# A change to a kernel

A Trainium2 kernel in raw Bass. Each change is traced through the code before it is run; then its result is given, and at the end why.

## The inputs

From the reference program:

~~~python
D_MODEL = 1024
BATCH = 1
SEQ = 512
DEPTH = 2
DEC_BATCH = 8
DEC_SEQ = 1
PAST_LEN = 256
PAGE_SIZE = 128
EPS = 1e-6
D_CONV = D_MODEL // 2
CONV_W = 3
D_CHUNK = D_MODEL // 2
N_CHUNK_HEADS = 4
CHUNK_HD = D_CHUNK // N_CHUNK_HEADS
CHUNK = 128
HEAD_DIM = 64
N_HEADS = D_MODEL // HEAD_DIM
N_KV = 4
HPG = N_HEADS // N_KV
CMP_BLOCK = 32
CMP_STRIDE = 16
SEL_BLOCK = 64
TOP_N = 16
WINDOW = 512
QBLOCK = 128
ROPE_THETA = 10000.0
SCALE = HEAD_DIM ** -0.5
NEG_INF = -1e30
FORCE_BONUS = 1e4
D_FF = ((8 * D_MODEL + 2) // 3 + 255) // 256 * 256
kernel_name = "hybrid_conv_chunkmlp_nsa_decoder_step"
_drawn_inputs = setup_inputs
def setup_inputs(seed: int = 0) -> dict:
    key = jax.random.key(seed)
    ks = jax.random.split(key, 24)
    f32 = jnp.float32
    def nrm(k, shape, scale):
        return jax.random.normal(k, shape, f32) * scale
    n_pages = PAST_LEN // PAGE_SIZE
    n_used = DEC_BATCH * n_pages
    n_phys = n_used + max(1, n_used // 4)
    page_table = jax.random.permutation(ks[0], n_phys)[:n_used].reshape(DEC_BATCH, n_pages).astype(jnp.int32)
    win_buf = min(WINDOW, PAST_LEN)
    in1_cols = N_HEADS * HEAD_DIM + 6 * N_KV * HEAD_DIM + 3 * N_HEADS
    return {
        "x_prompt": nrm(ks[1], (BATCH, SEQ, D_MODEL), 1.0),
        "x_sample": nrm(ks[2], (DEC_BATCH, DEC_SEQ, D_MODEL), 1.0),
        "state_conv": nrm(ks[3], (DEC_BATCH, CONV_W - 1, D_CONV), 1.0),
        "cache_kv": nrm(ks[4], (n_phys, PAGE_SIZE, 4, N_KV, HEAD_DIM), 1.0),
        "cache_win": nrm(ks[5], (DEC_BATCH, win_buf, 2, N_KV, HEAD_DIM), 1.0),
        "page_table": page_table,
        "norm_mix": 1.0 + nrm(ks[6], (DEPTH, D_MODEL), 0.05),
        "norm_ffn": 1.0 + nrm(ks[7], (DEPTH, D_MODEL), 0.05),
        "norm_final": 1.0 + nrm(ks[8], (D_MODEL,), 0.05),
        "w_in0": nrm(ks[9], (D_MODEL, 3 * D_CONV + 2 * D_CHUNK), D_MODEL ** -0.5),
        "conv_w": nrm(ks[10], (CONV_W, D_CONV), CONV_W ** -0.5),
        "norm_v": 1.0 + nrm(ks[11], (D_CHUNK,), 0.05),
        "w_spatial": nrm(ks[12], (N_CHUNK_HEADS, CHUNK, CHUNK), CHUNK ** -0.5),
        "b_spatial": 1.0 + nrm(ks[13], (N_CHUNK_HEADS, CHUNK), 0.1),
        "w_out0": nrm(ks[14], (D_CONV + D_CHUNK, D_MODEL), (D_CONV + D_CHUNK) ** -0.5),
        "w_in1": nrm(ks[15], (D_MODEL, in1_cols), D_MODEL ** -0.5),
        "pe_cmp": nrm(ks[16], (2, CMP_BLOCK, HEAD_DIM), 0.1),
        "w_cmp": nrm(ks[17], (2, CMP_BLOCK, HEAD_DIM, HEAD_DIM), (CMP_BLOCK * HEAD_DIM) ** -0.5),
        "w_out1": nrm(ks[18], (N_HEADS * HEAD_DIM, D_MODEL), (N_HEADS * HEAD_DIM) ** -0.5),
        "w_ffn_in": nrm(ks[19], (DEPTH, D_MODEL, 2 * D_FF), D_MODEL ** -0.5),
        "w_ffn_out": nrm(ks[20], (DEPTH, D_FF, D_MODEL), D_FF ** -0.5),
    }
def setup_inputs(seed=0):
    import zlib
    import numpy as np
    out = dict(_drawn_inputs(seed))
    spreads = {}
    factors = {}
    for name, (base, spread) in spreads.items():
        noise = np.random.default_rng([zlib.crc32(name.encode()), seed]).standard_normal(out[name].shape)
        drawn = base * np.exp(spread * noise) if base else spread * noise
        out[name] = jnp.asarray(drawn.astype(out[name].dtype))
    for name, factor in factors.items():
        out[name] = (out[name] * factor).astype(out[name].dtype)
    return out
~~~

## The kernel

This version passes the check below. Parts that the changes do not touch are left out, as marked.

~~~python
from contextlib import ExitStack, contextmanager
import concourse.bass as bass
import numpy as np
from concourse import mybir
F32, F32R, BF16, I32 = mybir.dt.float32, mybir.dt.float32r, mybir.dt.bfloat16, mybir.dt.int32
ALU, ACT, AX = mybir.AluOpType, mybir.ActivationFunctionType, mybir.AxisListType
P = 128
D = 1024
SEQ, NS = 512, 8
T = SEQ + NS
HALF = T // 2
KD = D // P
DC = 512
FT = DC // P
FF = 2816
KF = FF // P
# ... lines 17 to 26 left out
SLOT = 2048
KA, NB = 6, 8
PHASES = [("in0", 10, 20), ("out0", 4, 8), ("up0", 0, 44), ("down0", 4, 24),
          ("in1", 7, 13), ("inq", 4, 8), ("out1", 4, 8), ("up1", 0, 44), ("down1", 4, 24)]
S0, U0 = {}, {}
_s = _u = 0
for _n, _a, _b in PHASES:
    S0[_n], U0[_n] = _s, _u
# ... lines 35 to 44 left out
ORDER = [n for n, _, _ in PHASES]
def raw_of(name, j):
    b = (S0[name] + j) % 2
    slots = dict((n, k) for n, k, _ in PHASES)[name]
    if j < slots:
        return RAW0[name][b] + RAW[name] * (j // 2 + 1)
    nxt = ORDER[ORDER.index(name) + 1]
# ... lines 52 to 89 left out
LATE = KF - 4
# ... lines 91 to 119 left out
for _l in range(2):
    UP.append(Seg(f"up{_l}", _l, KF, (KF + NB) * _l, (7 * KF + 6 * NB) * _l, 0, UP_HOME, 7, (0, 1),
                  {o: U0[f"out{_l}"] + (6 if h < 4 else 8) for o, h in UP_HOME.items()}))
    _t = U0[f"down{_l}"]
    DOWN.append(Seg(f"down{_l}", _l, NB, (KF + NB) * _l + KF, (7 * KF + 6 * NB) * _l + 7 * KF, 4, DOWN_HOME, 6, (1, 0),
                    {o: _t + (0 if h in (3, 7) else 6 if h < 4 else 8) for o, h in DOWN_HOME.items()}))
# ... lines 126 to 134 stand in the diff
        return self.n if self.term is None else self.term + self.n
@contextmanager
def loop(eng, trips, per):
    with eng.Fori(0, trips) as t:
        first = {}
        for c, k in per:
# ... lines 141 to 148 left out
def program(nc, a, out):
    ctx = ExitStack()
    with ctx:
# ... lines 152 to 175 left out
        H = new("H", [P, KD, 2, T], F32R)
        g_at = lay[0]
        G = new("G", [P, KF, 2, T], F32R)
        wr_at = lay[0]
        WR = new("WR", [P, 2, SLOT])
        wh_at = lay[0]
        WH = new("WH", [P, 2, SLOT], F32R)
        WL = new("WL", [P, 2, SLOT], F32R)
# ... lines 184 to 192 left out
        TA = new("TA", [P, 2, T])
# ... lines 194 to 210 left out
        PG = ctx.enter_context(nc.psum_tensor("PG", [P, 2, 2, 512], F32))
        M = ctx.enter_context(nc.psum_tensor("M", [P, 4, 512], F32))
        def sem(name):
            return ctx.enter_context(nc.semaphore(name))
# ... lines 215 to 233 left out
        VN = [KVO[0:NS, 512 * b + 768:512 * b + 1024] for b in range(2)]
        CVS = at("CVS", [P, 2, P], F32, tmp_at + size([P, N_CA], F32) + 768 + size([P, QT, 48], F32))
        PTAB = at("PTAB", [1, 16], I32, s_end - 64)
        COS, SIN = CA[:, C_COS:C_COS + T], CA[:, C_SIN:C_SIN + T]
        FB = at("FB", [P, 3, 4, HALF], F32R, 2176)
        X1 = at("X1", [P, HALF], F32, 2176 + 3 * 4 * HALF * 4)
# ... lines 240 to 245 stand in the diff
        lo_at = wh_at + 2 * SLOT * 4 + (S0["out1"] + 1) % 2 * SLOT * 4
        hi_at = wh_at + (S0["out1"] + 1) % 2 * SLOT * 4
        def slots(name, places):
            return [at(f"{name}{n}", [P, 2, 256], F32, o) for n, o in enumerate(places)]
        def tiles(*which):
            return [s_at + t * T * 4 for t in which]
# ... lines 252 to 269 left out
        w_split = Count(sem("w_split"))
        tile_done = Count(sem("tile_done"))
        tile_out = Count(sem("tile_out"))
        h_ready = Count(sem("h_ready"))
        g_ready = Count(sem("g_ready"))
        a_hi = Count(sem("a_hi"))
# ... lines 276 to 283 left out
        t_gate = Count(sem("t_gate"))
        a_ghi = Count(sem("a_ghi"))
# ... lines 286 to 292 left out
        vec = Count(sem("vec"))
# ... lines 294 to 348 left out
        t_raw, t_hi, ta_ok, tb_ok, d_lo = (Count(sem(n)) for n in ("t_raw", "t_hi", "ta_ok", "tb_ok", "d_lo"))
        piece_hi, piece_lo = Count(sem("piece_hi")), Count(sem("piece_lo"))
# ... lines 351 to 379 left out
        def slot_free(sp, s):
            sp.wait_ge(w_split.sem, s + 1)
# ... lines 382 to 390 left out
        def sp_down(sp, l):
            sg, up, w = DOWN[l], UP[l], wdn[l]
            for j in range(4):
                s = S0[sg.name] + j
                if j < 2:
                    sp.wait_ge(u_lo.sem, up.lo_no[KF - 2 + j, "A22"])
# ... lines 397 to 400 left out
            for p in range(NB):
                if p < 2:
                    slot_free(sp, sg.slot + p)
                else:
                    sp.wait_ge(u_lo.sem, sg.lo_no[p - 2, "A12"])
# ... lines 406 to 410 left out
        def gemm_tile(pe, src, k0, nk, b, first_col, step, par, first, last, ready=None, between=None,
                      order=None, every=2, pieces=None):
            for at_k, kk in enumerate(order or range(nk)):
                if ready is not None:
                    pe.wait_ge(ready[0].sem, ready[1] + k0 + at_k + 1)
                if pieces is not None:
                    pe.wait_ge(piece_lo.sem, pieces[kk // 2])
                c = kk * step + first_col
                wh, wl = WH[:, b, c:c + P], WL[:, b, c:c + P]
                for hf, n, w in ((0, 0, wh), (0, 1, wh), (1, 0, wh), (1, 1, wh), (0, 2, wl), (1, 2, wl)):
                    cols = slice(hf * HALF, (hf + 1) * HALF)
                    x = src[:, k0 + kk, 1 if n == 1 else 0, cols]
                    mm = pe.matmul(PG[:, par, hf, 0:HALF], w, x, start=(first and at_k == 0 and n == 0),
                                   stop=(last and at_k == nk - 1 and n == 2))
# ... lines 425 to 445 stand in the diff
                body(trips, 0, 1, 1)
        def down_pair(c, q):
            return KA + 8 * c + 2 * q
        LEFT, RIGHT = slice(0, HALF), slice(HALF, T)
        def pe_down(pe, l):
            name = f"down{l}"
            pe.wait_ge(g_ready.sem, G0[name] + KA)
            for m in range(KD):
                s, u = S0[name] + m // 2, U0[name] + m
                if m:
                    pe.wait_ge(w_split.sem, s + 3)
                pe.wait_ge(tile_out.sem, u + 1)
                if m < 2:
                    pe.wait_ge(t_gate.sem, KF * (l + 1) - 1 + m)
# ... lines 460 to 465 stand in the diff
            else:
                pe.wait_ge(x_sum.sem, 15)
            for hf in range(2):
                mm = pe.matmul(M[:, hf, 0:HALF], ONES, ACC[:, hf * HALF:(hf + 1) * HALF], start=True, stop=True)
            st_done.on(mm)
# ... lines 471 to 487 left out
        def piece_low(pool, b, h):
            pool.wait_ge(piece_hi.sem, piece_lo.n + 1)
            cols = slice(h * 512, (h + 1) * 512)
            piece_lo.on(pool.tensor_tensor(WL[:, b, cols], WR[:, b, cols], WH[:, b, cols].bitcast(F32), ALU.subtract))
        DOWN_PIECES, IN1_PIECES = (1, 3, 2), (4, 5, 7, 6)
# ... lines 493 to 505 left out
        def res_dve(dve, i, m, gcol, par, done):
            r = m + 8 * i
            if i < 4:
                dve.wait_ge(a_hi.sem, m + 4 * i + 1)
                dve.wait_ge(*done)
# ... lines 511 to 528 left out
        def dve_project(dve, name, trips, tail=False, first=0):
            def drain(m, c):
                dve.wait_ge(tile_done.sem, m + U0[name] + 1)
# ... lines 532 to 535 left out
            if tail:
                drain(4 * trips, 0)
# ... lines 538 to 551 left out
        def wait_product(eng, sg, p, op):
            if op in ("A12", "S4"):
                eng.wait_ge(tile_done.sem, sg.tile + 2 * p + (1 if op == "A12" else 2))
            else:
                eng.wait_ge(u_prod.sem, sg.prod_no[p, op])
        def wait_home(eng, sg, p, op):
            if p:
                wait_product(eng, sg, p - 1, op)
            else:
                eng.wait_ge(tile_done.sem, sg.early[op])
# ... lines 562 to 564 left out
        def x_part(sg, p, name, n, q):
            if sg in DOWN:
                c = p // 4
                e = down_pair(c, q)
                if name == "B22":
                    return G[:, e + 1, n, RIGHT]
                if name in ("T4", "B21"):
                    h = int(name == "B21")
                    return G[:, e + 1, h, LEFT] if n else HB[:, 4 + 2 * c + h, q, :]
                if n:
# ... lines 575 to 581 stand in the diff
                return FB[:, {"B21": 0, "B22": 1, "B11": 2}[name], q, :]
            if name == "B11":
                return BL[:, q, :]
            return G[:, LATE + 2 * (name == "B22") + q // 2, 0, q % 2 * HALF:(q % 2 + 1) * HALF]
        def act_copy(act, sg, p, name):
            wait_raw(act, sg, p)
            if name == "A12":
                act.wait_ge(u_sum.sem, sg.sum_no[p, "S3"])
            elif p:
                act.wait_ge(u_sum.sem, sg.sum_no[p - 1, "S4" if name == "A21" else "S2"])
                if sg in DOWN and name == "A22":
                    act.wait_ge(d_lo.sem, NB * sg.l + p)
            plain(act)
            u_copy.on(act.activation(four(M[:, 1 if name == "A22" else 0, :]), quarter(sg, p, name), ACT.Copy))
        def act_high(act, sg, p, op):
            if op[0] == "S":
                act.wait_ge(u_sum.sem, sg.sum_no[p, op])
                src = four(sum_at(sg, p, op))
            else:
                wait_raw(act, sg, p)
                src = quarter(sg, p, op)
            wait_home(act, sg, p, op)
            plain(act)
            u_hi.on(act.activation(four(home(WH, sg, op)), src, ACT.Copy))
# ... lines 606 to 615 left out
        def dve_sum(dve, sg, p, op):
            c0 = 3 * (sg.base + p)
            if op in ("S1", "S3"):
# ... lines 619 to 624 left out
                if op == "S1":
                    ins = dve.tensor_tensor(four(sum_at(sg, p, op)), four(M[:, 0, :]), quarter(sg, p, "A22"), ALU.add)
                else:
                    if p == 1:
                        dve.wait_ge(tile_done.sem, sg.tile)
                    ins = dve.tensor_tensor(four(sum_at(sg, p, op)), quarter(sg, p, "A11"), four(M[:, 0, :]), ALU.subtract)
            elif op == "S2":
# ... lines 632 to 635 left out
                elif sg in DOWN:
                    dve.wait_ge(u_lo.sem, UP[sg.l].lo_no[KF - 1, "S2"])
                ins = dve.tensor_tensor(sum_at(sg, p, op), M[:, 1, :], sum_at(sg, p, "S3"), ALU.subtract)
            else:
# ... lines 640 to 642 left out
                ins = dve.tensor_tensor(sum_at(sg, p, op), M[:, 0, :], sum_at(sg, p, "S2"), ALU.subtract)
# ... lines 644 to 652 left out
        def act_out_blocks(act, l):
            name, i, gcol = f"out{l}", 2 * l + 1, G_FFN[l]
            for m in range(KD):
# ... lines 656 to 659 left out
                if m == 6:
                    act.wait_ge(tile_done.sem, U0[name] + 6)
# ... lines 662 to 670 left out
                act.wait_ge(tile_out.sem, m + U0[name] + 3)
# ... lines 672 to 693 left out
        def dve_out_blocks(dve, l):
            name, i = f"out{l}", 2 * l + 1
            for m in range(KD):
                q, hf = m // 2, TA[:, m % 2, :]
# ... lines 698 to 700 left out
                dve.wait_ge(tile_done.sem, m + U0[name] + 1)
# ... lines 702 to 713 left out
                def low(name):
                    dst, high = x_part(UP[l], 0, name, 1, q), x_part(UP[l], 0, name, 0, q).bitcast(F32)
                    src = TB[:, 0:HALF] if name == "T1" else hf[:, HALF:T] if name == "B22" else hf[:, 0:HALF]
                    return dve.tensor_tensor(dst, src, high, ALU.subtract)
# ... lines 718 to 740 left out
        def pe_blocks(pe, sg):
            l, down = sg.l, sg in DOWN
            def product(p, op, qs=range(4)):
                par, other = sg.par(p), OTHER[op]
                bank = M[:, 2, 0:HALF] if op in ("S2", "S3", "A22") else PG[:, par, int(op in ("S1", "S4")), 0:HALF]
                wh, wl = home(WH, sg, op), home(WL, sg, op)
                for q in qs:
                    if down and p % 4 == 0 and other == "B22":
                        pe.wait_ge(g_ready.sem, G0[f"down{l}"] + down_pair(p // 4, q) + 2)
                    elif down and p % 4 == 0:
                        n = 2 if other in ("T4", "B21") else 1
# ... lines 752 to 758 stand in the diff
                        mm = pe.matmul(bank, w[:, q * P:(q + 1) * P], x_part(sg, p, other, n, q),
                                       start=op in ("A11", "S1", "S2") and q == 0 and n == 0 and w is wh,
                                       stop=op in ("A12", "A22", "S4") and q == 3 and w is wl,
                                       skip_group_check=True)
                if q == 3:
                    (tile_done if op in ("A12", "S4") else u_prod).on(mm)
            for p, op in sg.pe_seq:
# ... lines 766 to 769 left out
                if op == "A11":
                    if p < 2:
                        pe.wait_ge(tile_out.sem, sg.tile + 1 + p)
                    elif down:
                        pe.wait_ge(tile_out.sem, sg.tile + 2 * p)
                    elif p - 2 < LATE:
                        pe.wait_ge(g_ready.sem, G0[f"down{l}"] + p - 1)
                    else:
                        pe.wait_ge(t_gate.sem, KF * l + p - 1)
                if op == "S2" and p:
                    pe.wait_ge(tile_out.sem, sg.tile + 2 * p + 1)
                if op == "A12":
                    pe.wait_ge(u_first.sem, sg.base + p + 1)
                if op in ("S3", "A22", "S4"):
                    pe.wait_ge(u_add.sem, 4 * (sg.base + p) + {"S3": 1, "A22": 2, "S4": 3}[op])
                if (p, op) == (0, "S2") and not down:
                    product(p, op, range(3))
                elif (p, op) == (0, "A12") and not down:
                    product(p, op, range(3))
                    pe.wait_ge(u_sum.sem, sg.sum_no[0, "S4"])
# ... lines 790 to 799 left out
        def block_sums(dve, sg):
# ... lines 801 to 807 left out
            def u3(p):
# ... lines 809 to 811 left out
                wait_product(dve, sg, p, "S1")
# ... lines 813 to 816 left out
            def high_right(p):
                wait_product(dve, sg, p, "S4")
                return dve.tensor_tensor(turn(p)[2], turn(p)[2], U2, ALU.add)
            return u2, u3, low_left, high_right
        def dve_up(dve, l):
# ... lines 822 to 825 left out
            def rstd(hf):
# ... lines 827 to 829 left out
                if hf:
                    dve.wait_ge(vec.sem, vec.now)
# ... lines 832 to 838 left out
            def gate_rows(p):
                tile_out.on(high_right(p))
                dve.wait_ge(tile_out.sem, tile_out.now)
                u_scaled.on(dve.tensor_tensor(both(p), both(p), halves(RSTD[:, :]), ALU.mult))
            def gate(p):
                dve.wait_ge(a_silu.sem, KF * l + p + 1)
                dve.wait_ge(tile_out.sem, tile_out.now)
                dst = both(p) if p < LATE else halves(GR[:, p, 1, :])
# ... lines 847 to 853 stand in the diff
                elif p % 2 == 0:
                    g_ready.on(dve.tensor_tensor(GR[:, p, 0, RIGHT], GR[:, p, 1, RIGHT], src[:, 0, :], ALU.subtract))
# ... lines 856 to 863 stand in the diff
            for p in range(KF + 1):
                if p:
                    u3(p - 1)
                    if p == 1:
                        dve_sum(dve, sg, p, "S3")
# ... lines 869 to 887 left out
        def act_up(act, l):
# ... lines 889 to 891 left out
            def silu(p):
                act.wait_ge(u_scaled.sem, KF * l + p + 1)
                plain(act)
                a_silu.on(act.activation(both(p), both(p), ACT.Silu))
            def g_high(p):
                src = both(p)
                act.wait_ge(t_gate.sem, KF * l + p + 1)
# ... lines 899 to 906 left out
            for p in range(KF):
                nxt = p + 1 < KF
# ... lines 909 to 933 left out
            for op in ("A11", "S1", "S2"):
                wait_product(act, sg, KF - 1, op)
                split_piece(act, b, sg.home[op])
            act.sem_inc(w_hi.sem, 1)
            silu(KF - 1)
        def pool_up(pool, l):
            sg = UP[l]
            for p, op in sg.lo_seq:
                pool_low(pool, sg, p, op)
            for op in ("A11", "S1", "S2"):
# ... lines 944 to 1001 stand in the diff
            dve_sum(dve, sg, 0, "S2")
            drain(6)
            dve_sum(dve, sg, 0, "S4")
            drain(7)
            def h_low(m):
                if l == 0:
                    dve.wait_ge(a_hi.sem, m + 8 * 2 - 7)
                    dve.wait_ge(tile_out.sem, sg.tile + NB + m + 3)
# ... lines 1010 to 1012 left out
            def add_rows(p):
# ... lines 1014 to 1018 left out
                dve.wait_ge(vec.sem, vec.now)
# ... lines 1020 to 1048 left out
        def act_down(act, l):
            sg, name = DOWN[l], f"down{l}"
            def slot(j):
                split_hi(act, (S0[name] + j) % 2, raw_of(name, j), (tile_done, U0[name] + 2 * (j - 1)), KA * 256)
            def high(c, q):
                e, h = down_pair(c, q), 4 + 2 * c
                act.wait_ge(t_raw.sem, 8 * l + 4 * c + q + 1)
# ... lines 1056 to 1084 stand in the diff
            high(1, 2)
            high(1, 3)
            act_copy(act, sg, 0, "A21")
            act_copy(act, sg, 0, "A22")
            act_high(act, sg, 0, "A11")
            act_high(act, sg, 0, "S1")
# ... lines 1091 to 1094 left out
            for p in range(NB):
                nxt = p + 1 < NB
                if p:
                    act_high(act, sg, p, "S3")
                    act_copy(act, sg, p, "A12")
                    act_high(act, sg, p, "S2")
                act_first(act, sg, p)
# ... lines 1102 to 1118 stand in the diff
                for op in ("S1", "S2", "A11", "S3"):
                    wait_product(act, sg, NB - 1, op)
                    split_piece(act, b, sg.home[op])
                act.sem_inc(w_hi.sem, 1)
            for x in range(2):
                res(NB - 1, x)
        def pool_down(pool, l, split_lo):
# ... lines 1126 to 1137 stand in the diff
                pool.wait_ge(acc_ok.sem, 9 * (i - 1) + m + 1)
# ... lines 1139 to 1153 stand in the diff
                pool.wait_ge(piece_lo.sem, piece_lo.n)
                pool.sem_inc(w_split.sem, 1)
            for m in range(6, KD):
                add_square(m)
        def sp_up(sp, l):
            w, sg = wup[l], UP[l]
# ... lines 1160 to 1169 left out
        STEPS = [(gp, i, jp, br) for gp in range(2) for two in ((3, 0), (2, 1)) for jp in range(2) for br in range(2)
# ... lines 1171 to 1210 left out
        def drains(eng, mine, q, copies, after=()):
# ... lines 1212 to 1216 left out
            for dst, src in copies:
                ins = eng.activation(dst, src, ACT.Copy) if mine else eng.tensor_copy(dst, src)
# ... lines 1219 to 1245 left out
        def sp_layer1(sp):
            for j in range(2):
                sp.wait_ge(u_lo.sem, DOWN[0].lo_no[NB - 2 + j, "A12"])
# ... lines 1249 to 1258 left out
            sp.wait_ge(g_ready.sem, 8 + KF)
            sp.wait_ge(tile_done.sem, U0["in1"])
# ... lines 1261 to 1320 left out
            sp.wait_ge(tile_done.sem, U0["out1"])
# ... lines 1322 to 1344 left out
        def swap_keys(sp, r):
            sp.wait_ge(tile_out.sem, U0["in1"] + ROPE_K[r] - 8 + 3)
            swap_rows(sp, P0[:, 4 + r, :], P0[:, ROPE_K[r], :], d_swk[r])
        def swap_rows(sp, dst, src, done):
            for x in range(4):
                sp.dma_start(dst[32 * x:32 * x + 32, :], src[32 * (x ^ 1):32 * (x ^ 1) + 32, :]).then_inc(done, 16)
        def swap_queries(sp, m):
            sp.wait_ge(tile_out.sem, U0["inq"] + m + 3)
# ... lines 1353 to 1355 left out
        def load_compress(sp, kv):
            if kv:
                sp.wait_ge(tile_done.sem, U0["inq"] + 6)
# ... lines 1359 to 1381 left out
        def pool_layer1(pool, split_lo):
# ... lines 1383 to 1386 left out
            pool.wait_ge(tile_done.sem, U0["in1"])
# ... lines 1388 to 1392 left out
            pool.wait_ge(tile_done.sem, U0["out1"])
# ... lines 1394 to 1399 left out
            pool.wait_ge(w_split.sem, 2 + S0["out1"] + 1)
# ... lines 1401 to 1412 left out
        def rope_keys(dve, r):
# ... lines 1414 to 1418 left out
            dve.wait_ge(vec.sem, vec.now)
# ... lines 1420 to 1492 left out
        def pe_attention(pe):
# ... lines 1494 to 1584 left out
            for hu in range(len(STEPS) + 1):
                now, late = banks(hu) if hu < len(STEPS) else [], banks(hu - 1) if hu else []
                if hu >= 9 and FIRST[hu - 1]:
                    pe.wait_ge(o_out.sem, 2 * (hu // 8) - 1 if hu % 8 == 1 else 2 * (hu // 8))
                def products():
                    for q, kt in late[-1:] * (hu > 0 and FIRST[hu - 1]) + late[0:len(late) - (hu > 0 and FIRST[hu - 1])]:
                        pv(hu - 1, q, kt)
# ... lines 1592 to 1610 left out
        def out1_half(pe, c, hf, ready=None):
# ... lines 1612 to 1744 left out
        def dve_attention(dve):
            NB, SUM, F = (ST8[:, 8 * n:8 * n + 8] for n in (1, 2, 3))
# ... lines 1747 to 1879 left out
        def dve_samples(dve, chain):
            def soft_in(n):
                MXS, NBS, _, _ = smp_stats(n)
# ... lines 1883 to 1889 left out
            def gate(n):
                _, _, SMS, FS = smp_stats(n)
# ... lines 1892 to 1963 left out
        def act_attention(act):
# ... lines 1965 to 1983 left out
            NB, SUM, F = (ST8[:, 8 * n:8 * n + 8] for n in (1, 2, 3))
# ... lines 1985 to 2020 left out
            def exp_s(n):
                _, NBS, SMS, _ = smp_stats(n)
# ... lines 2023 to 2047 left out
        FINAL = [(0, 0, M[:, 0]), (1, 0, M[:, 1]), (2, 0, M[:, 2]), (3, 0, PG[:, 0, 0]), (0, 1, PG[:, 0, 1]),
# ... lines 2049 to 2051 left out
        def pe_final(pe):
            def turn(k):
                i, hf, bank = FINAL[k]
# ... lines 2055 to 2057 left out
                if k >= 2:
                    pe.wait_ge(tile_out.sem, DOWN[1].tile + 2 * NB + (1 if k == 2 else 2))
                pe.wait_ge(a_hi.sem, 8 * 2 + (8 if hf else 4))
# ... lines 2061 to 2072 left out
        def fin_out(k):
            i, hf, bank = FINAL[k]
# ... lines 2075 to 2097 left out
        def _(sp):
# ... lines 2099 to 2136 left out
            for k, (i, hf, _) in enumerate(FINAL):
                fin_wait(sp, k)
                if i < QT:
                    sp.dma_start(out[0][0, i * P:(i + 1) * P, hf * 512:(hf + 1) * 512],
                                 YO[:, i, hf * 512:(hf + 1) * 512]).then_inc(d_out, 16)
                else:
                    sp.dma_start(out[1][:, 0, hf * 512:(hf + 1) * 512], YS[:, hf * 512:(hf + 1) * 512]).then_inc(d_out, 16)
# ... lines 2144 to 2146 left out
        def _(pool):
            pool.sem_inc(w_split.sem, 2)
# ... lines 2149 to 2157 left out
            def split_lo(s, b, width=SLOT):
                pool.wait_ge(w_hi.sem, s + 1)
                for c in range(0, width, 512):
                    cols = slice(c, min(c + 512, width))
                    low = pool.tensor_tensor(WL[:, b, cols], WR[:, b, cols], WH[:, b, cols].bitcast(F32), ALU.subtract)
# ... lines 2163 to 2183 left out
        def _(pe):
# ... lines 2185 to 2251 left out
            for u in range(20):
# ... lines 2253 to 2257 left out
                if u % 2 == 0:
                    pe.wait_ge(w_split.sem, u // 2 + 3)
                pe.wait_ge(tile_out.sem, u + 1)
                tile_done.on(gemm_tile(pe, H, 0, KD, u // 2 % 2, u % 2 * P, 256, u % 2, True, True,
                                       (h_ready, 0) if u == 0 else None, between))
                between()
# ... lines 2264 to 2270 stand in the diff
            pe_blocks(pe, UP[1])
            pe_down(pe, 1)
            pe_final(pe)
        @block.scalar
        def _(act):
            def x_square(n):
                act.wait_ge(t_drain.sem, n + 1)
                kk, cols = ((slice(n % 2 * 4, n % 2 * 4 + 4), slice(n // 2 * P, (n // 2 + 1) * P)) if n < 8 else
# ... lines 2279 to 2288 left out
            def gelu_v(x):
                act.wait_ge(tile_out.sem, x + 3)
# ... lines 2291 to 2296 left out
            def gelu_u(x):
                act.wait_ge(tile_out.sem, 4 + x + 3)
                u = P0[:, 12 + FO[x], :]
                ug_ok.on(act.activation(u, u, ACT.Gelu_apprx_tanh))
            def y_high(k):
                if k < FT:
                    act.wait_ge(y_ok.sem, k + 1)
                else:
                    act.wait_ge(tile_out.sem, 16 + k - FT + 3)
# ... lines 2306 to 2344 left out
        def _(dve):
            dve.sem_inc(tile_out.sem, 2)
# ... lines 2347 to 2350 left out
            for i in range(QT):
                for hf in range(2):
                    n = 2 * i + hf
                    t_drain.on(take(n, XT[:, 4 * hf:4 * hf + 4, i * P:(i + 1) * P],
                                    M[:, n % 4, :].rearrange("p (k t) -> p k t", k=4)))
            t_drain.on(take(8, XT[:, :, SEQ:T], M[:, 0, 0:64].rearrange("p (k n) -> p k n", k=KD)))
            t_drain.on(take(9, GAINS[:, :], M[:, 1, 0:N_GAIN]))
            dve.wait_ge(t_drain.sem, 10)
            for m in range(KD):
                dve.wait_ge(a_hi.sem, m + 1)
# ... lines 2361 to 2364 left out
            def in0_out(u):
                dve.wait_ge(tile_done.sem, u + 1)
# ... lines 2367 to 2375 left out
            def v_norm():
                dve.wait_ge(stdv_ok.sem, 1)
                vec.on(dve.reciprocal(ACV[:, :], ACV[:, :]))
                dve.wait_ge(vec.sem, vec.now)
# ... lines 2380 to 2390 left out
            def chunk_y(x):
# ... lines 2392 to 2400 left out
                dve.wait_ge(vec.sem, vec.now)
# ... lines 2402 to 2404 left out
            def conv(x):
                f = FO[x]
                z, co = P0[:, 8 + f, :], P0[:, 4 + f, :]
                dve.wait_ge(tile_out.sem, tile_out.now)
# ... lines 2409 to 2413 left out
                def mac(dst, src, j):
                    dve.wait_ge(vec.sem, vec.now)
# ... lines 2416 to 2422 left out
                dve.wait_ge(vec.sem, vec.now)
                vec.on(dve.tensor_tensor(co, co, RSTD[:, :], ALU.mult))
            def conv_y(x):
                dve.wait_ge(tile_done.sem, 16 + x + 1)
                dve.wait_ge(vec.sem, vec.now)
                tile_out.on(dve.tensor_tensor(halves(TG[:, x % 2, :]), sets(x % 2), halves(P0[:, 4 + FO[x], :]), ALU.mult))
                dve.wait_ge(tile_out.sem, tile_out.now)
# ... lines 2430 to 2485 left out
~~~

## The check

Each version is built for the chip and then run in the instruction-level simulator with its race detector on. The run must end, and the outputs must be finite and agree with the reference within bounds. A version can fail by a data race, a semaphore race, a deadlock, NaN or inf, wrong values, a read of memory that it has not written, or a refusal by the build. The simulator fills memory that was never written with NaN and refuses most reads of bytes that still belong to an earlier tile.

## Change 1, to the kernel above

~~~diff
--- before.py
+++ after.py
@@ -126,9 +126,9 @@
 class Count:
     def __init__(self, sem):
         self.sem, self.n, self.term = sem, 0, None
-    def on(self, ins):
-        ins.then_inc(self.sem, 1)
-        self.n += 1
+    def on(self, ins, n=1):
+        ins.then_inc(self.sem, n)
+        self.n += n
         return ins
     @property
     def now(self):
@@ -240,6 +240,7 @@
         assert 2176 + 13 * HALF * 4 <= sw_at + 2 * T * 4
         HB = at("HB", [P, 8, 4, HALF], F32R, h_at)
         HBR, GR = at("HBR", [P, 8, 4, HALF], F32, h_at), at("GR", [P, KF, 2, T], F32, g_at)
+        G4, GR4 = (x[:, :, :, :].rearrange("p k n (h c) -> p k (n h) c", h=2) for x in (G, GR))
         WHR, WLR = (at(n, [P, 2, SLOT], F32, wh_at + x * 2 * SLOT * 4) for x, n in enumerate(("WHR", "WLR")))
         BL = at("BL", [P, 4, HALF], F32R, sq_at)
         S2T = at("S2T", [P, 512], F32, tmp_end - 2048)
@@ -425,21 +426,22 @@
                 if between is not None and at_k % every == every - 1 and at_k < nk - 1:
                     between()
             return mm
-        def pe_wide(pe, name, src, trips, ready, tail=False, stat=None, order=None, pieces=None):
-            def body(t, j0, slots, tiles_of, stat=None, ready=None, pieces=None):
+        def pe_wide(pe, name, src, trips, ready, tail=False, stat=None, order=None, first_slot=None):
+            def body(t, j0, slots, tiles_of, stat=None, ready=None):
                 for j in range(j0, j0 + slots):
                     s, b = t * 2 + S0[name] + j, (S0[name] + j) % 2
-                    if j or pieces is None:
-                        pe.wait_ge(w_split.sem, s + 3)
+                    if j == 0 and first_slot is not None:
+                        first_slot(pe)
+                        continue
+                    pe.wait_ge(w_split.sem, s + 3)
                     for c in range(tiles_of):
                         u, par = t * 4 + U0[name] + 2 * j + c, (U0[name] + c) % 2
                         pe.wait_ge(tile_out.sem, u + 1)
                         tile_done.on(gemm_tile(pe, src, 0, KD, b, c * P, 256, par, True, True,
-                                               ready if j == j0 and c == 0 else None, order=order,
-                                               pieces=pieces if j == 0 and c == 0 else None))
+                                               ready if j == j0 and c == 0 else None, order=order))
                         if stat is not None and j == j0 and c == 0:
                             pe_stat(pe, stat)
-            body(0, 0, 2, 2, stat, ready, pieces)
+            body(0, 0, 2, 2, stat, ready)
             with loop(pe, trips - 1, [(tile_done, 4)]) as t:
                 body(t, 2, 2, 2)
             if tail:
@@ -460,6 +462,30 @@
                 tile_done.on(gemm_tile(pe, G, 0, KA, s % 2, m % 2 * P, 256, u % 2, True, True,
                                        pieces=[7 * l + x for x in DOWN_PIECES] if m == 0 else None))
             pe_blocks(pe, DOWN[l])
+        def in1_first(pe):
+            b, u = S0["in1"] % 2, U0["in1"]
+            def products(c, kk, n):
+                w = (WL if n == 1 else WH)[:, b, kk * 256 + c * P:kk * 256 + (c + 1) * P]
+                for hf in range(2):
+                    mm = pe.matmul(PG[:, (u + c) % 2, hf, 0:HALF], w, H[:, kk, n // 2, hf * HALF:(hf + 1) * HALF],
+                                   start=kk == 0 and n == 0, stop=kk == KD - 1 and n == 2)
+                if kk == KD - 1 and n == 2:
+                    tile_done.on(mm)
+            for h in range(2):
+                for c in range(2):
+                    pe.wait_ge(tile_out.sem, u + c + 1)
+                    for kk in range(4 * h, 4 * h + 4):
+                        if c == 0:
+                            pe.wait_ge(piece_lo.sem, IN1_PIECES[kk // 2])
+                            pe.wait_ge(a_hi.sem, kk + 9)
+                        products(c, kk, 0)
+                        products(c, kk, 1)
+                if h == 0:
+                    pe_stat(pe, 2)
+            for c in range(2):
+                for kk in range(KD):
+                    pe.wait_ge(h_ready.sem, kk + 9)
+                    products(c, kk, 2)
         def pe_stat(pe, i):
             if i:
                 pe.wait_ge(acc_ok.sem, 9 * i)
@@ -575,7 +601,7 @@
                     return G[:, e, int(name in ("B11", "T3")), LEFT if name in ("T2", "B11") else RIGHT]
                 if c == 0:
                     return HB[:, {"T2": 0, "T1": 1, "B11": 2, "T3": 3}[name], q, :]
-                return BL[:, q, :] if name == "B11" else FB[:, {"T1": 0, "T3": 1, "T2": 2}[name], q, :]
+                return BL[:, q, :] if name == "T3" else FB[:, {"T2": 0, "T1": 1, "B11": 2}[name], q, :]
             if name[0] == "T":
                 return HB[:, int(name[1]) - 1 + 4 * n, q, :]
             if n == 0:
@@ -752,7 +778,7 @@
                         if p and q < 2:
                             pe.wait_ge(ta_ok.sem, 4 * l + 2 * q + n)
                         else:
-                            pe.wait_ge(tb_ok.sem, 12 * l + (4 if p else 0) + 2 * q + n)
+                            pe.wait_ge(tb_ok.sem, 8 * l + (2 * q if p else q // 2 * 2) + n)
                     if p == 0 and not down:
                         pe.wait_ge(b_ok.sem, 16 * l + 4 * q + {"B11": 1, "T1": 2, "B21": 3, "B22": 3}.get(other, 4))
                     for n, w in ((0, wh), (1, wh), (0, wl)):
@@ -847,7 +873,7 @@
                 t_gate.on(dve.tensor_tensor(dst, both(p), halves(TB[:, :]), ALU.mult))
             def g_low(p):
                 src = both(p)
-                dve.wait_ge(a_ghi.sem, (KF - 2) * l + p + 1)
+                dve.wait_ge(a_ghi.sem, (LATE + 1) * l + p + 1)
                 dve.wait_ge(t_gate.sem, t_gate.now)
                 if p < KA:
                     g_ready.on(dve.tensor_tensor(halves(G[:, p, 1, :]), src, halves(G[:, p, 0, :].bitcast(F32)), ALU.subtract))
@@ -856,8 +882,8 @@
                 else:
                     e = p - 1
                     dve.wait_ge(g_ready.sem, g_ready.now)
-                    vec.on(dve.tensor_tensor(GR[:, e, 0, LEFT], src[:, 1, :], GR[:, e, 0, RIGHT], ALU.subtract))
-                    vec.on(dve.tensor_tensor(GR[:, e, 1, RIGHT], src[:, 1, :], GR[:, e, 1, RIGHT], ALU.subtract))
+                    vec.on(dve.tensor_tensor(GR4[:, e, 0:4:3, :], src[:, 1, :].unsqueeze(1).to_broadcast([P, 2, HALF]),
+                                             GR4[:, e, 1:4:2, :], ALU.subtract))
                     dve.wait_ge(vec.sem, vec.now)
                     t_raw.on(dve.tensor_tensor(GR[:, p, 0, LEFT], src[:, 0, :], GR[:, e, 0, LEFT], ALU.subtract))
                     g_ready.on(dve.tensor_tensor(G[:, p, 1, RIGHT], src[:, 1, :], G[:, p, 0, RIGHT].bitcast(F32), ALU.subtract))
@@ -944,58 +970,62 @@
                 piece_low(pool, S0[f"down{l}"] % 2, sg.home[op])
             pool.wait_ge(piece_lo.sem, piece_lo.n)
             pool.sem_inc(w_split.sem, 1)
-        def even_low(eng, done, c, q):
-            e = down_pair(c, q)
-            if c == 0:
-                done.on(eng.tensor_tensor(fours(G, e), fours(GR, e), HB[:, 0:4, q, :].bitcast(F32), ALU.subtract))
-            else:
-                eng.tensor_tensor(G[:, e, :, RIGHT], GR[:, e, :, RIGHT], FB[:, 0:2, q, :].bitcast(F32), ALU.subtract)
-                eng.tensor_tensor(G[:, e, 0, LEFT], GR[:, e, 0, LEFT], FB[:, 2, q, :].bitcast(F32), ALU.subtract)
-                done.on(eng.tensor_tensor(G[:, e, 1, LEFT], GR[:, e, 1, LEFT], BL[:, q, :].bitcast(F32), ALU.subtract))
-        def odd_low(eng, done, c, q):
-            o, h = down_pair(c, q) + 1, 4 + 2 * c
-            done.on(eng.tensor_tensor(G[:, o, :, LEFT], GR[:, o, :, LEFT], HB[:, h:h + 2, q, :].bitcast(F32), ALU.subtract))
-        def fours(x, e):
-            return x[:, e, :, :].rearrange("p n (h c) -> p (n h) c", h=2)
+        def even_low(eng, done, q):
+            e = down_pair(1, q)
+            eng.tensor_tensor(G4[:, e, 0:3, :], GR4[:, e, 0:3, :], FB[:, 0:3, q, :].bitcast(F32), ALU.subtract)
+            done.on(eng.tensor_tensor(G4[:, e, 3, :], GR4[:, e, 3, :], BL[:, q, :].bitcast(F32), ALU.subtract))
+        def odd_low(eng, done, q):
+            o = down_pair(1, q) + 1
+            done.on(eng.tensor_tensor(G4[:, o, 0:4:2, :], GR4[:, o, 0:4:2, :], HBR[:, 6:8, q, :], ALU.subtract))
         def dve_down(dve, l):
             sg, name = DOWN[l], f"down{l}"
             u2, u3, low_left, high_right = block_sums(dve, sg)
-            def late(q):
-                e = down_pair(1, q)
-                o = e + 1
+            def late_13():
                 dve.wait_ge(tile_done.sem, U0[name])
                 dve.wait_ge(t_gate.sem, t_gate.now)
-                g_ready.on(dve.tensor_tensor(GR[:, e, 0, RIGHT], GR[:, e, 1, RIGHT], GR[:, e, 1, LEFT], ALU.subtract))
-                dve.wait_ge(g_ready.sem, g_ready.now)
-                vec.on(dve.tensor_tensor(GR[:, e, 0, LEFT], GR[:, o, 1, RIGHT], GR[:, e, 0, RIGHT], ALU.subtract))
-                vec.on(dve.tensor_tensor(GR[:, e, 1, RIGHT], GR[:, o, 1, RIGHT], GR[:, e, 1, RIGHT], ALU.subtract))
+                e, o = GR4[:, LATE:KF:2], GR4[:, LATE + 1:KF:2]
+                vec.on(dve.tensor_tensor(e[:, :, 1, :], e[:, :, 3, :], e[:, :, 2, :], ALU.subtract))
                 dve.wait_ge(vec.sem, vec.now)
-                t_raw.on(dve.tensor_tensor(GR[:, o, 0, LEFT], GR[:, o, 1, LEFT], GR[:, e, 0, LEFT], ALU.subtract))
-                dve.wait_ge(a_ghi.sem, (KF - 2) * l + LATE + q - 1)
-                g_ready.on(dve.tensor_tensor(G[:, o, 1, RIGHT], GR[:, o, 1, RIGHT], G[:, o, 0, RIGHT].bitcast(F32), ALU.subtract))
-            def low(c, q):
-                e, n = down_pair(c, q), 8 * l + 4 * c + q
+                vec.on(dve.tensor_tensor(e[:, :, 0:4:3, :], o[:, :, 3, :].unsqueeze(2).to_broadcast([P, 2, 2, HALF]),
+                                         e[:, :, 1:4:2, :], ALU.subtract))
+            def late_4():
+                e, o = GR4[:, LATE:KF:2], GR4[:, LATE + 1:KF:2]
+                dve.wait_ge(vec.sem, vec.now)
+                t_raw.on(dve.tensor_tensor(o[:, :, 0, :], o[:, :, 2, :], e[:, :, 0, :], ALU.subtract), 2)
+                dve.wait_ge(a_ghi.sem, (LATE + 1) * (l + 1))
+                g_ready.on(dve.tensor_tensor(G4[:, LATE + 1:KF:2, 3, :], o[:, :, 3, :], o[:, :, 1, :], ALU.subtract), KF - LATE)
+            def low_even(q):
+                e = slice(KA + 2 * q, KA + 2 * q + 4, 2)
+                dve.wait_ge(t_hi.sem, 2 * (8 * l + q + 1) + 1)
+                tb_ok.on(dve.tensor_tensor(G4[:, e], GR4[:, e], HBR[:, 0:4, q:q + 2, :].rearrange("p a q c -> p q a c"), ALU.subtract))
+            def low_odd(q):
+                o = slice(KA + 2 * q + 1, KA + 2 * q + 5, 2)
+                dve.wait_ge(t_hi.sem, 2 * (8 * l + q + 1) + 2)
+                tb_ok.on(dve.tensor_tensor(G4[:, o, 0:4:2, :], GR4[:, o, 0:4:2, :],
+                                           HBR[:, 4:6, q:q + 2, :].rearrange("p a q c -> p q a c"), ALU.subtract))
+            def low(q):
+                n = 8 * l + 4 + q
                 dve.wait_ge(t_hi.sem, 2 * n + 1)
-                even_low(dve, tb_ok, c, q)
+                even_low(dve, tb_ok, q)
                 dve.wait_ge(t_hi.sem, 2 * n + 2)
-                odd_low(dve, tb_ok, c, q)
+                odd_low(dve, tb_ok, q)
             def drain(m):
                 u = U0[name] + m
                 dve.wait_ge(tile_done.sem, u + 1)
                 tile_out.on(dve.tensor_tensor(halves(XT[:, m, :]), halves(XT[:, m, :]), sets(u % 2), ALU.add))
-            late(2)
+            late_13()
             drain(0)
-            low(0, 0)
+            late_4()
+            low_even(0)
             drain(1)
-            low(0, 1)
-            low(0, 2)
+            low_odd(0)
             drain(2)
-            low(0, 3)
-            late(3)
+            low_even(2)
             drain(3)
-            low(1, 2)
+            low_odd(2)
             drain(4)
-            low(1, 3)
+            low(2)
+            low(3)
             dve_sum(dve, sg, 0, "S1")
             dve_sum(dve, sg, 0, "S3")
             drain(5)
@@ -1056,29 +1086,26 @@
                 act.wait_ge(tile_done.sem, U0[name])
                 plain(act)
                 if c == 0:
-                    t_hi.on(act.activation(HB[:, 0:4, q, :], fours(GR, e), ACT.Copy))
+                    t_hi.on(act.activation(HB[:, 0:4, q, :], GR4[:, e], ACT.Copy))
                 else:
-                    act.activation(FB[:, 0:2, q, :], GR[:, e, :, RIGHT], ACT.Copy)
-                    act.activation(FB[:, 2, q, :], GR[:, e, 0, LEFT], ACT.Copy)
-                    t_hi.on(act.activation(BL[:, q, :], GR[:, e, 1, LEFT], ACT.Copy))
+                    act.activation(FB[:, 0:3, q, :], GR4[:, e, 0:3, :], ACT.Copy)
+                    t_hi.on(act.activation(BL[:, q, :], GR4[:, e, 3, :], ACT.Copy))
                 t_hi.on(act.activation(HB[:, h:h + 2, q, :], GR[:, e + 1, :, LEFT], ACT.Copy))
-            def high22(q):
-                o = down_pair(1, q) + 1
-                act.wait_ge(t_gate.sem, KF * l + o + 1)
+            def high22():
+                act.wait_ge(t_gate.sem, KF * (l + 1))
                 act.wait_ge(tile_done.sem, U0[name])
                 plain(act)
-                a_ghi.on(act.activation(G[:, o, 0, RIGHT], GR[:, o, 1, RIGHT], ACT.Copy))
+                a_ghi.on(act.activation(G4[:, LATE + 1:KF:2, 1, :], GR4[:, LATE + 1:KF:2, 3, :], ACT.Copy))
             def res(p, x):
                 m = p % 4 * 2 + x
                 res_act(act, 2 * l + 2, m, (G_MIX[1], G_FIN)[l], x, (tile_out.sem, sg.tile + 2 * p + x + 3))
             slot(1)
-            high22(2)
+            high22()
             high(0, 0)
             high(0, 1)
             high(0, 2)
             slot(2)
             high(0, 3)
-            high22(3)
             high(1, 0)
             high(1, 1)
             slot(3)
@@ -1102,17 +1129,17 @@
                 act_high(act, sg, p, "A22")
                 if nxt:
                     act_high(act, sg, p + 1, "A11")
+                act_high(act, sg, p, "S4")
+                if nxt:
+                    act_copy(act, sg, p + 1, "A21")
                 if p > 4:
                     res(p - 1, 0)
                 if nxt:
-                    act_copy(act, sg, p + 1, "A21")
+                    act_high(act, sg, p + 1, "S1")
+                    act_high(act, sg, p + 1, "A12")
                     act_copy(act, sg, p + 1, "A22")
                 if p > 4:
                     res(p - 1, 1)
-                act_high(act, sg, p, "S4")
-                if nxt:
-                    act_high(act, sg, p + 1, "S1")
-                    act_high(act, sg, p + 1, "A12")
             if l == 0:
                 b = S0["in1"] % 2
                 act.wait_ge(w_raw[b], raw_of("in1", 0))
@@ -1126,12 +1153,12 @@
             sg, name = DOWN[l], f"down{l}"
             def slot(j):
                 split_lo(S0[name] + j, (S0[name] + j) % 2, KA * 256)
-            def low(c, q):
-                n = 8 * l + 4 * c + q
+            def low(q):
+                n = 8 * l + 4 + q
                 pool.wait_ge(t_hi.sem, 2 * n + 1)
-                even_low(pool, ta_ok, c, q)
+                even_low(pool, ta_ok, q)
                 pool.wait_ge(t_hi.sem, 2 * n + 2)
-                odd_low(pool, ta_ok, c, q)
+                odd_low(pool, ta_ok, q)
             def add_square(m):
                 i = 2 * l + 2
                 pool.wait_ge(a_sq.sem, 8 * (i - 1) + m + 1)
@@ -1139,15 +1166,16 @@
                 pool.tensor_tensor(ACC[:, :], ACC[:, :], TG[:, m % 2, :], ALU.add).then_inc(acc_ok.sem, 1)
             slot(1)
             slot(2)
-            low(1, 0)
             slot(3)
+            low(0)
             for p, op in sg.lo_seq:
                 pool_low(pool, sg, p, op)
                 if (p, op) == (0, "A12"):
-                    low(1, 1)
-                if p > 4 and op == "S4":
-                    for x in range(2):
-                        add_square(2 * (p - 5) + x)
+                    low(1)
+                if op == ("A12" if p < 7 else "S4") and p > 5 or (p, op) == (7, "A12"):
+                    m = 4 if op == "S4" else 2 * (p - 6)
+                    add_square(m)
+                    add_square(m + 1)
             if l == 0:
                 for op in ("S1", "S2", "A11", "S3"):
                     piece_low(pool, S0["in1"] % 2, sg.home[op])
@@ -2264,7 +2292,7 @@
             pe_wide(pe, "out0", G, 2, (g_ready, G0["out0"]), order=[FT + f for f in FO] + list(FO))
             pe_blocks(pe, UP[0])
             pe_down(pe, 0)
-            pe_wide(pe, "in1", H, 3, (h_ready, 8), tail=True, stat=2, pieces=IN1_PIECES)
+            pe_wide(pe, "in1", H, 3, None, tail=True, first_slot=in1_first)
             pe_inq(pe)
             pe_attention(pe)
             pe_out1(pe)
~~~

### Trace

1. Hunks in order.
- `Count.on` gains `n`.
- `G4`, `GR4` are quarter views of G and GR.
- `pe_wide` loses `pieces` and gains `first_slot`.
- `in1_first` is new: PG banks, WH/WL, H, and waits on `piece_lo`, `a_hi`, `h_ready`, `tile_out`.
- `x_part` changes which parts sit in FB and BL.
- `tb_ok` constants go to 8 per layer; `a_ghi` constants go to LATE+1 per layer.
- `g_low` merges two subtractions into one.
- `even_low`, `odd_low`, `late_13`, `late_4`, `low_even`, `low_odd` replace the per-pair helpers.
- `high` and `high22` are merged on ScalarE.
- `act_down`'s loop order moves S4, S1, A12, the copies and `res`.
- `pool_down` moves `low` and `add_square`.
- The in1 call uses `first_slot`.

2. Views. G is [P, 22, 2, 520], and `"p k n (h c) -> p k (n h) c"` gives quarters 0 = n0 LEFT, 1 = n0 RIGHT, 2 = n1 LEFT, 3 = n1 RIGHT. T = 2·260, so one step of 260 covers all four. Slice `0:4:3` is {0,3}, `1:4:2` is {1,3}, and `0:4:2` is {0,2}.

3. Does `x_part` find what was stored? `high(1,q)` stores `GR4[:, e, 0:3]` in FB 0..2 and quarter 3 in BL. The G line gives T2 = 0, T1 = 1, B11 = 2, T3 = 3. The new line `{"T2": 0, "T1": 1, "B11": 2}` with T3 in BL agrees, and `even_low` subtracts the same pairs. The extent of BL is unchanged. What else lives at `sq_at` is left out; B11 was read there for every p in 4..7, just as T3 is now.

4. `g_low` arithmetic. Old: q0 = src1 − q1, q3 = src1 − q3. New: out {0,3}, in {1,3}, src1 broadcast. These are the same values; q3 is updated onto itself and q0 is not an input. One `vec` increment is followed by `vec.now`, so that count follows.

5. `late_13` with LATE=18: e = 18,20 and o = 19,21. The gate wrote quarters 2 and 3. First e1 = e3 − e2, then a wait, then {e0,e3} = o3 − {e1,e3}. `late_4` waits for `vec.now`, forms o0 = o2 − e0, then o3 = o3 − o1 after `a_ghi`. The old formulas match one for one. ScalarE reads o3 in `high22`, and the overwrite waits for `a_ghi` (LATE+1)(l+1) = 19 or 38: 18 from p<18 plus the one merged copy. `high22` waits for `t_gate` 22(l+1), so both odd tiles exist.

6. Counts with n>1. `t_raw` stands at 6 after p = 7..17 and goes to 8; `high(1,2)` waits for 8l+7 and `high(1,3)` for 8l+8. `g_ready` goes 18 → 22; the B22 waits are G0+20 and G0+22. Before, `late` gave two each, so totals hold and `8 + KF` in `sp_layer1` stays right. Is an increment of 2 or 4 on a compute instruction legal? The Trainium skill's overview says compute semaphores step by 1, against 16 for DMA. The kernel already uses `sem_inc(..., 2)`, but that is a sequencer operation and proves little about `then_inc`. This stays a small risk.

7. `tb_ok` per layer: low_even(0)=1, low_odd(0)=2, low_even(2)=3, low_odd(2)=4, low(2)=5,6, low(3)=7,8. PE at p=0, q=1 waits for 0+n, q=3 for 2+n; at p=4, q=2 for 4+n, q=3 for 6+n. With n 1 for even parts and 2 for odd ones, each wait meets its writer. `ta_ok` 4l+2q+n is met by two increments for each of low(0) and low(1).

8. `low_even(0)` takes tiles 6,8 and HBR[0:4, 0:2]; the wait is t_hi ≥ 2(8l+1)+1, the even copy of high(0,1). `low_odd(2)` takes 11,13 and waits for 2(8l+3)+2. Operands have three free dims: [2,4,260] with steps (q 260, a 1040, c 1) on HBR. The skill's scalar-operand page describes `s3s3d3_tt` as three 3-D patterns, which these fit if the partition is counted apart. All are SBUF on VectorE, and the outputs are F32R as before.

9. Start of down. Could DVE block PE? drain(0) precedes `late_4`, whose `a_ghi` needs `high22` on ScalarE after slot(1), which waits for `tile_done` U0. `low_even(0)` needs high(0,1), ahead of slot(2). `low_even(2)` needs high(0,3) behind slot(2), which waits for two tiles, 0 and 1; neither needs a down drain. Slot(3) waits for four tiles; tile 3 needs drain(1). low(2) comes after drain(4), and high(1,2) is behind slot(3). No cycle.

10. Pool start: slots 1, 2, 3, then low(0), whose high(1,0) precedes slot(3) on ScalarE. low(1) after (0,A12) has its copy much earlier. Both feed only p in 4..7.

11. ScalarE loop. The `u_hi` order was A22, A11, S4, S1, A12 and still is, so the `u_hi` numbering holds; the copies are still A21 then A22. S4(p) needs the DVE sum from copy A12(p), already issued. S1(p+1) needs A21(p+1), already issued. A12(p+1) waits for product A12(p), whose high was issued an iteration before. The exposed point: `res(p-1,1)` is now behind `act_high S1(p+1)`. If DVE did `h_low` of that m before dve_sum S1(p+1), it would hang. DVE's loop order is left out and is not decided here.

12. Squares. Pool adds 0,1 at (6,A12), 2,3 at (7,A12), 4,5 at (7,S4), 6,7 last. ScalarE makes m=0 at p=5, then A12(6), then m=1; so Pool reaches add 0 and 1. m=2 and A12(7) and m=3 at p=6; Pool then adds 2 and 3. S4(7) precedes m=4,5. Even if m must wait for add m−1, each is reachable: m=3 waits for 2, after A12(7) high; m=5 waits for 4, after S4(7). `res_act`'s own wait is left out. The in1 pieces come before res(7) on both engines.

13. `in1_first`. Tiles c=0,1 use PG parities apart, with two hf each: four banks. Each bank has one start (kk=0,n=0) and one stop (kk=7,n=2), so no zero region is cleared twice. Products are WH·Hhi, WL·Hhi, WH·Hlo, the same three. `tile_out` u+2 holds c=1 until every down tile is drained. `pe_stat` writes M 0 and 1, other banks.

14. Its inputs: `piece_lo` 4,5,7,6 covers kk pairs, and Pool waited for `piece_hi`, so WH is covered too. High H waits for `a_hi` kk+9, equal to `h_low`'s own m+9. Low H waits for `h_ready` kk+9, as (h_ready, 8) did. c=1 reuses data already waited for on the same queue. `tile_done` rises twice, in tile order. H[m] coincides with HB[m]; m=6,7 are written by res(7), after the last blocks drain.

15. Would the early stat hang? It waits for `acc_ok` 18, which needs squares 6,7 from res(7) and the pieces, none of which needs an in1 product. kk=4..7 follow. The `continue` skips only j=0; slot 1 still waits for s+3. out0 keeps its `ready`.

16. Weighing: arithmetic and every printed count agree. The riskiest new access is PE's early read of high H in `in1_first`, closed by `pe.wait_ge(a_hi.sem, kk + 9)`. What remains is a possible hang from the unseen DVE order in step 11 and the increments above 1. The forecast is a pass.

Verdict before the run: it passes the check (chance of passing: 77 in 100).

### Result

The version read memory that it had not written, or went out of bounds.

~~~text
RuntimeError: Attempt to read data for sbuf tensor GR_114 (id: 71) accessed memory that's potentially conflicting with
  - G_54 (line 154, 
~~~

## Trying a fix

The message, cut after "line 154, ", says that a read through GR_114 met bytes that still belong to G_54. In `late_4` the last subtraction reads `o[:, :, 1, :]`, a slice of `GR4`. Those bytes, quarter 1 of tiles 19 and 21, were written by `high22` through `G4`; the wait for `a_ghi` orders the two, but the read uses the wrong tensor. The removed line read `G[:, o, 0, RIGHT].bitcast(F32)`. The repair must read through G with a bitcast; sending the ScalarE write through GR instead would give up its F32R output. Quarters 0, 2 and 3 were written through GR and stay. The same slip stands in `low_even`, `low_odd` and `odd_low`: they read `HBR` where `high` wrote `HB`. These are mended too.

~~~diff
--- before.py
+++ after.py
@@ -977,5 +977,5 @@
         def odd_low(eng, done, q):
             o = down_pair(1, q) + 1
-            done.on(eng.tensor_tensor(G4[:, o, 0:4:2, :], GR4[:, o, 0:4:2, :], HBR[:, 6:8, q, :], ALU.subtract))
+            done.on(eng.tensor_tensor(G4[:, o, 0:4:2, :], GR4[:, o, 0:4:2, :], HB[:, 6:8, q, :].bitcast(F32), ALU.subtract))
         def dve_down(dve, l):
             sg, name = DOWN[l], f"down{l}"
@@ -994,14 +994,16 @@
                 t_raw.on(dve.tensor_tensor(o[:, :, 0, :], o[:, :, 2, :], e[:, :, 0, :], ALU.subtract), 2)
                 dve.wait_ge(a_ghi.sem, (LATE + 1) * (l + 1))
-                g_ready.on(dve.tensor_tensor(G4[:, LATE + 1:KF:2, 3, :], o[:, :, 3, :], o[:, :, 1, :], ALU.subtract), KF - LATE)
+                g_ready.on(dve.tensor_tensor(G4[:, LATE + 1:KF:2, 3, :], o[:, :, 3, :],
+                                             G[:, LATE + 1:KF:2, 0, RIGHT].bitcast(F32), ALU.subtract), KF - LATE)
             def low_even(q):
                 e = slice(KA + 2 * q, KA + 2 * q + 4, 2)
                 dve.wait_ge(t_hi.sem, 2 * (8 * l + q + 1) + 1)
-                tb_ok.on(dve.tensor_tensor(G4[:, e], GR4[:, e], HBR[:, 0:4, q:q + 2, :].rearrange("p a q c -> p q a c"), ALU.subtract))
+                tb_ok.on(dve.tensor_tensor(G4[:, e], GR4[:, e],
+                                           HB[:, 0:4, q:q + 2, :].bitcast(F32).rearrange("p a q c -> p q a c"), ALU.subtract))
             def low_odd(q):
                 o = slice(KA + 2 * q + 1, KA + 2 * q + 5, 2)
                 dve.wait_ge(t_hi.sem, 2 * (8 * l + q + 1) + 2)
                 tb_ok.on(dve.tensor_tensor(G4[:, o, 0:4:2, :], GR4[:, o, 0:4:2, :],
-                                           HBR[:, 4:6, q:q + 2, :].rearrange("p a q c -> p q a c"), ALU.subtract))
+                                           HB[:, 4:6, q:q + 2, :].bitcast(F32).rearrange("p a q c -> p q a c"), ALU.subtract))
             def low(q):
                 n = 8 * l + 4 + q
~~~

Each patched operand now names the tensor through which ScalarE wrote the bytes, with the same addresses, shapes and dtype, so ownership agrees and no count or space total moves. Reads of `GR4` elsewhere touch only quarters written through GR. The risk is a second fault that the first hid: the new ScalarE order against the left-out DVE loop, the early in1 products, or the increments of 2 and 4. A pass is more likely than not. Chance of passing: 76 in 100.

The patched version failed with a data race.

~~~text
RaceCondition: Single-core race (core 0)
READ(WH_56) without proper synchronization with prior op WRITE(WH_56) which is Activation instruction #516, but this READ is only synchronized with Activation instructions through #515.
Prior Instruction I-16523 : ACT Activation out=[dt.float32r@WH_56_set:[[4096, 128], [1, 2048]]] in=[dt.float32@WR_55_set:[[4096, 128], [1, 2048]], 0, 1, 0] func=ActivationFunctionType.Copy  update:S[w_hi]++1
Current Instruction I-8341 :  PE Matmult wait:S[a_hi]>=9 out=[dt.float32@PG_set:[[2048, 128], [1, 260]]] in=[dt.float32r@H_53_set:[[8320, 128], [1, 260]], dt.float32r@WH_56_set:[[4096, 128], [1, 128]]] start_tensor_calc=True stop_tensor_calc=False tile_size=(128, 128) tile_position=(0, 0) 
~~~

### A second try, on top of the first

The first fault is gone; the run reaches in1 and shows another that it hid. The READ, with `a_hi` ≥ 9 and start True, is `products(0, 0, 0)` of `in1_first`. Slot 0 of in1 is split in pieces, but the conflicting WRITE, Activation #516, fills 2048 columns and raises `w_hi`: a whole slot. `pe_wide` ends in1 with `body(trips, 0, 1, 1)`. There `j` is 0 again, and the closure's `first_slot` is still set, so `in1_first` runs twice. In place of `w_split` for slot `3 * 2 + S0["in1"]`, 24, also in buffer 0, it uses waits long met. `w_split` for slot 23 likely explains #515. The removed code passed `pieces` only to the first call; the repair passes `first_slot` likewise.

~~~diff
--- before.py
+++ after.py
@@ -428,5 +428,5 @@
             return mm
         def pe_wide(pe, name, src, trips, ready, tail=False, stat=None, order=None, first_slot=None):
-            def body(t, j0, slots, tiles_of, stat=None, ready=None):
+            def body(t, j0, slots, tiles_of, stat=None, ready=None, first_slot=None):
                 for j in range(j0, j0 + slots):
                     s, b = t * 2 + S0[name] + j, (S0[name] + j) % 2
@@ -442,5 +442,5 @@
                         if stat is not None and j == j0 and c == 0:
                             pe_stat(pe, stat)
-            body(0, 0, 2, 2, stat, ready)
+            body(0, 0, 2, 2, stat, ready, first_slot)
             with loop(pe, trips - 1, [(tile_done, 4)]) as t:
                 body(t, 2, 2, 2)
~~~

The parameter shadows the closure and is None in the loop and the tail, so the tail waits for `w_split` at slot 24 and computes its single tile with one `tile_done`, where a second `in1_first` gave two. All in1 counts return to their former totals. The run had already passed layer 0, the first use of the new ScalarE order. Left open are layer 1's later waits and final values, which no run has reached. Chance of passing: 88 in 100.

The patched version passed the check.

The run confirms both repairs together in the simulator; the patched version was not run on a chip. Passing `first_slot` only to the first `body` call cures the slot race. The bitcasts only change the name of the reads, so that part quiets the ownership check while bytes and order stay. The message names only GR_114, which fits the read in `late_4`; no message names HBR, and no run tested the three HBR reads alone. Nothing of the change is given up, and no printed line shows another place to mend. The link of #515 to slot 23 was a guess at left-out lines, which no run tested alone.

## Why change 1 failed

Two rules decide the case. Bytes under two overlaid tensors belong, for the checker, to the name that last wrote them, and most reads must use that name. The rule comes from the message and the check's text, not from a skill page. The `bitcast(F32)` on G and HB protected these reads before the change. Address, bytes and order are the same under either name, and the waits on `a_ghi` and `t_hi` follow the copies' completion. So the rename satisfies the checker, and these reads would not harm a chip (not run).

The second rule is order: a matmul may read a weight slot only after a wait that covers the split of that slot. Before the change only the first `body` call received `pieces`; the default of None made the tail wait for `w_split`. `in1_first` has fixed counts, met since its first pass, so a second pass orders nothing against the split of the tail's slot. The engines run unsynchronized, so that race is real on a chip as well (not run).

The trace in hindsight. Step 5 passed `late_4` by its algebra, "o3 = o3 − o1 after `a_ghi`", and never asked under which name o1 was written. Step 8 quoted `HBR` and checked only its shape and wait, although `high` writes `HB[:, 0:4, q, :]`.

Step 15 is false too: "The `continue` skips only j=0". The tail call also starts at j = 0, as the second run showed. Its second `in1_first` would give two `tile_done` increments instead of one (14 tiles, where 3 trips of 4 plus 1 make 13). Step 16's "every printed count agree" falls with it, and its list of what remains leaves out both faults.

The worry of step 6 about increments above 1 is settled for the simulator only: the patched version keeps them.

To carry over. When a change regroups accesses over aliased tensors, check for each read, quarter by quarter, that it uses the name that last wrote those bytes. When a special case is keyed on a loop index, run every call of the body, the tail included.
